# A change to a kernel

A Trainium2 kernel in raw Bass. Each change is traced through the code before it is run; then its result is given, and at the end why.

## The inputs

From the reference program:

~~~python
D_MODEL = 1024
BATCH = 1
SEQ = 512
DEPTH = 1
GRID_W = 64
CTX_LEN = 256
RET_HEADS = 4
RET_QK_DIM = 128
RET_V_DIM = 256
RET_CHUNK = 128
ROPE_THETA = 10000.0
RET_QK_W = RET_HEADS * RET_QK_DIM
RET_V_W = RET_HEADS * RET_V_DIM
SGU_GROUPS = 4
SGU_CHUNK = 128
SGU_WIDTH = 1024
N_EXPERTS = 16
EC_CAPACITY_FACTOR = 2
D_EXPERT = 1024
LN_EPS = 1e-6
DEEPNORM_ALPHA = (2.0 * DEPTH) ** 0.25
DEEPNORM_BETA = (8.0 * DEPTH) ** -0.25
IN_WIDTHS = (RET_QK_W, RET_QK_W, RET_V_W, RET_V_W, SGU_WIDTH, SGU_WIDTH, D_MODEL, D_MODEL)
IN_OFFSETS = tuple(sum(IN_WIDTHS[:i + 1]) for i in range(len(IN_WIDTHS) - 1))
D_IN = sum(IN_WIDTHS)
kernel_name = "hybrid_retention_sgu_ecmoe_dit"
~~~

The reference program's inputs, by name, type and shape:

~~~text
x: float32 [1, 512, 1024]
c: float32 [1, 1024]
ctx: float32 [1, 256, 1024]
c_ctx: float32 [1024]
w_ada: float32 [1, 1024, 6144]
b_ada: float32 [1, 6144]
w_in: float32 [1, 1024, 7168]
b_in: float32 [1, 7168]
ret_decay_f: float32 [1, 4]
ret_decay_b: float32 [1, 4]
ret_gn_w: float32 [1, 1024]
ret_gn_b: float32 [1, 1024]
sgu_ln_w: float32 [1, 1024]
sgu_ln_b: float32 [1, 1024]
sgu_w: float32 [1, 4, 128, 128]
sgu_b: float32 [1, 4, 128]
w_pa: float32 [1, 1024, 1024]
w_pb: float32 [1, 1024, 1024]
w_o: float32 [1, 1024, 1024]
b_o: float32 [1, 1024]
ln1_w: float32 [1, 1024]
ln1_b: float32 [1, 1024]
w_router: float32 [1, 1024, 16]
b_router: float32 [1, 16]
w_gate: float32 [1, 16, 1024, 1024]
w_up: float32 [1, 16, 1024, 1024]
w_down: float32 [1, 16, 1024, 1024]
ln2_w: float32 [1, 1024]
ln2_b: float32 [1, 1024]
~~~

## The kernel

This version passes the check below. Parts that the changes do not touch are left out, as marked.

~~~python
from contextlib import ExitStack
import numpy as np
import concourse.bass as bass
from concourse import mybir
F32 = mybir.dt.float32
F32R = mybir.dt.float32r
ALU = mybir.AluOpType
ACT = mybir.ActivationFunctionType
AX_X = mybir.AxisListType.X
P = 128
BANKS = 8
BANK = 512
# ... lines 13 to 24 left out
        self.number, self.bank, self.drainer = {}, {}, {}
        self.names, self.turn = [], 0
    def add(self, name, drainer, bank=None, banks=BANKS):
        if bank is None:
            bank = self.turn % banks
            self.turn = bank + 1
        self.number[name] = len(self.names) + 1
        self.bank[name], self.drainer[name] = bank, drainer
        self.names.append(name)
# ... lines 34 to 40 left out
def shape_constants(seq, heads_dim):
# ... lines 42 to 56 left out
    rope = np.stack([both, turn, both * scale, turn * scale], 1).astype(np.float32)
    return table, np.ascontiguousarray(rope.reshape(seq // P, P, 4, heads_dim))
def mixer_and_experts(nc, t):
    x_d, ctx_d, out_d = t["x"], t["ctx"], t["out"]
    _, SEQ, D = x_d.shape
    CTX = ctx_d.shape[1]
    HEADS = t["ret_decay_f"].shape[1]
    D_IN = t["w_in"].shape[2]
    NE = t["w_gate"].shape[1]
    FE = t["w_gate"].shape[3]
    DK = 128
    DV = t["ret_gn_w"].shape[1] // HEADS
    QW, VW = HEADS * DK, HEADS * DV
    GROUPS = t["sgu_w"].shape[1]
    T, C, K = SEQ // P, CTX // P, D // P
    CAP = CAPACITY_FACTOR * SEQ // NE
    PAIRS = NE // 2
    CHUNKS = 12
    assert (T, C, K, CAP, QW, VW, FE) == (4, 2, 8, 64, 512, 1024, 1024)
    OFF_Q, OFF_K, OFF_V = 0, QW, 2 * QW
    OFF_G = OFF_V + VW
    OFF_U, OFF_VS, OFF_GA, OFF_GB = OFF_G + VW, OFF_G + VW + D, OFF_G + VW + 2 * D, OFF_G + VW + 3 * D
    assert OFF_GB + D == D_IN
    w_in, w_pa, w_pb, w_o = (t[n][0] for n in ("w_in", "w_pa", "w_pb", "w_o"))
    GROUP_LIST = [("k", w_in, OFF_K), ("q", w_in, OFF_Q), ("v0", w_in, OFF_V), ("v1", w_in, OFF_V + 512),
# ... lines 82 to 86 left out
    ORDER = [g[0] for g in GROUP_LIST]
    number_of = {name: i for i, name in enumerate(ORDER)}
# ... lines 89 to 91 left out
    J = Jobs()
# ... lines 93 to 98 left out
    J.turn = 0
# ... lines 100 to 124 left out
    for half in range(2):
# ... lines 126 to 130 left out
    J.add("swT", "act")
    group_jobs("vs0")
    group_jobs("vs1")
    for half in range(2):
        group_jobs(f"u{half}")
        for c in range(4 * half, 4 * half + 4):
            J.add(("sp", c), "dve")
    for i in range(8):
# ... lines 139 to 149 stand in the diff
    raw_uses = [("ada", k) for k in range(K)]
    rows_left = [("row", n) for n in range(2 * K)]
    raw_uses += [(ORDER[0], 0), (ORDER[0], 1)]
    for gi, g in enumerate(ORDER):
        if gi + 1 < len(ORDER):
            raw_uses += [(ORDER[gi + 1], 0), (ORDER[gi + 1], 1)]
# ... lines 156 to 159 left out
    with ExitStack() as ctx:
        small_at = [SBUF_START]
        def small(name, shape, dt=F32):
# ... lines 163 to 167 left out
        def at(kib, name, shape, dt=F32):
            return nc.alloc_sbuf_tensor_at(name, list(shape), dt, offset=place(kib))
        def sem(name):
            return ctx.enter_context(nc.semaphore(name))
        ps = ctx.enter_context(nc.psum_tensor("banks", [P, BANKS, BANK], F32))
        ident_slots = small("ident_slots", [P, P + 64 + 4])
# ... lines 174 to 177 left out
        vec_rows = small("vec_rows", [80, P])
# ... lines 179 to 195 left out
        decay = small("decay", [P, 2 * HEADS])
        decay_w = small("decay_w", [P, 4, 2 * HEADS])
# ... lines 198 to 201 left out
        w_router = small("w_router_s", [P, K, NE])
        b_router = small("b_router_s", [NE, 1])
# ... lines 204 to 210 left out
        w_hi = at(32, "w_hi", [P, 2, 2048], F32R)
        w_lo = at(48, "w_lo", [P, 2, 2048], F32R)
        h_hi = at(64, "h_hi", [P, K, SEQ], F32R)
        h_lo = at(80, "h_lo", [P, K, SEQ], F32R)
        x_in = at(96, "x_in", [P, T + C, D])
# ... lines 216 to 220 left out
        tables = at(202, "tables", [P, 6 * P])
# ... lines 222 to 226 left out
        b_row = at(160, "b_row", [P, 2 * QW + VW])
        rope = at(168, "rope", [P, T, 4, DK])
# ... lines 229 to 246 left out
        mod_rows = at(152, "mod_rows", [P, 4 * D])
# ... lines 248 to 259 left out
        b_o = at(112, "b_o_s", [P, D])
        ln_rows = at(200, "ln_rows", [P, 2, D])
        ln_tmp = at(144, "ln_tmp", [P, 2, D])
        h2 = at(112, "h2", [P, T, D])
# ... lines 264 to 271 left out
        RING = 8
# ... lines 273 to 284 left out
        ln2_rows = at(64, "ln2_rows", [P, 2, D])
        raw_landed = [sem(f"raw_landed{i}") for i in range(RAW)]
        ring_landed = [sem(f"ring_landed{i}") for i in range(RING)]
        vec_landed = sem("vec_landed")
        x_landed = [sem(f"x_landed{i}") for i in range(T + C)]
        ident_landed = sem("ident_landed")
        tables_landed = sem("tables_landed")
        decay_landed = sem("decay_landed")
        b_row_landed = sem("b_row_landed")
        rope_landed = sem("rope_landed")
        router_landed = sem("router_landed")
# ... lines 296 to 301 left out
        b_o_landed = sem("b_o_landed")
        ln1_landed = sem("ln1_landed")
        ln2_landed = sem("ln2_landed")
# ... lines 305 to 314 left out
        ada_used = sem("ada_used")
# ... lines 316 to 318 left out
        hi_made = sem("hi_made")
        lo_made = sem("lo_made")
        half_used = sem("half_used")
        exp_in = sem("exp_in")
# ... lines 323 to 334 left out
        y_made = sem("y_made")
        rows_summed = sem("rows_summed")
        w_applied = sem("w_applied")
# ... lines 338 to 343 stand in the diff
        acc_scaled = sem("acc_scaled")
        h2_split = sem("h2_split")
        out_ready = sem("out_ready")
# ... lines 347 to 349 left out
        chunk_used = sem("chunk_used")
# ... lines 351 to 356 left out
        def wait_full(eng, job):
            eng.wait_ge(bank_full, J.full(job))
        def wait_drained(eng, job):
            eng.wait_ge(drained_by[J.drainer[job]], J.drained(job))
        def bank(job):
            return ps[:, J.bank[job], :]
        def last_job(g):
            return (g, T + C - 1) if g in WITH_CTX else (g, 3)
        def wait_raw(eng, use):
            n = raw_at[use]
# ... lines 367 to 372 stand in the diff
            if half == 0:
                eng.wait_ge(half_used, gi)
            else:
                wait_full(eng, last_job(ORDER[gi - 1]))
        vec = nc.vector
        act_e = nc.scalar
        pool_e = nc.gpsimd
        block = ctx.enter_context(nc.Block())
        expert_w = [t[n].rearrange("l e (c k p) f -> (l e) c p k f", k=2, p=P) for n in ("w_gate", "w_up", "w_down")]
# ... lines 382 to 387 stand in the diff
                    was, was_part = raw_uses[n - RAW]
                    if was == "ada":
                        sp.wait_ge(ada_used, was_part + 1)
# ... lines 391 to 397 stand in the diff
                elif kind == "row":
                    k, side = part % K, part // K
                    sp.dma_start(slot, w_ada[k * P:(k + 1) * P, 2 * D * (1 + side):2 * D * (2 + side)])\
                        .then_inc(raw_landed[n % RAW], 16)
                else:
                    _, w, first = GROUP_LIST[number_of[kind]]
                    rows = w[part * 4 * P:(part + 1) * 4 * P, first:first + 512].rearrange("(k p) n -> p k n", p=P)
                    sp.dma_start(slot.rearrange("p (k n) -> p k n", k=4), rows).then_inc(raw_landed[n % RAW], 16)
            def load_chunk(i, c):
                pair, m = c // CHUNKS, c % CHUNKS
                for e in range(2):
                    sp.dma_start(ring[c % RING][:, e, :, :], expert_w[m // 4][4 * i + (2 * pair + e), m % 4])\
                        .then_inc(ring_landed[c % RING], 16)
            for c in range(2 * CHUNKS):
                if c == 0:
                    wait_full(sp, ("gb1", 3))
                    sp.wait_ge(ln1_landed, 32)
# ... lines 415 to 421 stand in the diff
                if c >= RING:
                    sp.wait_ge(chunk_used, c - RING + 1)
                load_chunk(0, c)
            with sp.Fori(1, PAIRS // 2) as i:
# ... lines 426 to 431 stand in the diff
                    sp.wait_ge(out_ready, i + 1)
                else:
                    sp.wait_ge(last_ready, 1)
                sp.dma_start(out_v[i], xa[:, i, :]).then_inc(stored, 16)
            sp.wait_ge(stored, 16 * T)
        @block.gpsimd
        def _(pool):
# ... lines 439 to 442 left out
            def rsqrt(out, var, n):
                turn[0] += 1
                pool.wait_ge(var_ready, turn[0])
                pool_e.tensor_scalar(out, var, LN_EPS, None, ALU.add).then_inc(eps_added, 1)
                pool.wait_ge(eps_added, turn[0])
# ... lines 448 to 453 stand in the diff
            pool.wait_ge(rows_zeroed, 1)
            pool.dma_start(mod_rows[0:1, :], t["b_ada"][:, 2 * D:6 * D]).then_inc(rows_started, 16)
            wait_full(pool, ("oT", 7))
            for j, row in enumerate((t["b_in"][0, OFF_VS:OFF_VS + D], t["sgu_ln_w"][0], t["sgu_ln_b"][0])):
                pool.dma_start(vs_rows[:, j, :], row.partition_broadcast(P)).then_inc(vs_rows_landed, 16)
# ... lines 459 to 465 left out
                    pool_e.tensor_tensor(vs_s[:, i - 1, :], vs_s[:, i - 1, :], vs_rows[:, 2, :], ALU.add)\
                        .then_inc(vs_made, 1)
# ... lines 468 to 476 stand in the diff
                rsqrt(l_rstd[:, 2 * i:2 * i + 1], l_moments[:, 2 * i, 1:2], 1)
            def h2_rsqrt(i):
# ... lines 479 to 482 left out
            def h2_shift(i):
                pool.wait_ge(sc_applied, i + 1)
                pool_e.tensor_tensor(h2[:, i, :], h2[:, i, :], mod_rows[:, D:2 * D], ALU.add).then_inc(h2_made, 1)
            pool.wait_ge(ln1_landed, 32)
            for i in range(T + 2):
                if i < T:
# ... lines 489 to 495 stand in the diff
            wait_full(pool, ("wo1", 3))
# ... lines 497 to 505 stand in the diff
                if i >= 1:
                    pool.wait_ge(w_applied, T + i)
                    pool_e.tensor_tensor(xa[:, i - 1, :], xa[:, i - 1, :], ln2_rows[:, 1, :], ALU.add)\
                        .then_inc(out_ready, 1)
        @block.scalar
        def _(act):
            pieces = ((0, t["c"][0]), (8, t["c_ctx"]), (16, t["b_ada"][0, 0:2 * D]), (32, t["b_in"][0, OFF_G:OFF_G + 2 * D]),
                      (48, t["b_in"][0, OFF_GA:OFF_GA + 2 * D]), (64, t["ret_gn_w"][0]), (72, t["ret_gn_b"][0]))
# ... lines 514 to 532 stand in the diff
            act_e.activation(cols[:, :], bank("cols")[:, 0:80], ACT.Copy).then_inc(act_drained, 1)
            for i in range(T + C):
                for h in range(2):
                    wait_full(act, ("xT", i, h))
                    act_e.activation(xn_t[:, 4 * h:4 * h + 4, i * P:(i + 1) * P],
                                     bank(("xT", i, h)).rearrange("p (k n) -> p k n", k=4), ACT.Copy)\
                        .then_inc(act_drained, 1)
            def high_part(gi, half):
                use = (ORDER[gi], half)
                wait_raw(act, use)
                wait_weights_free(act, gi, half)
                act_e.activation(w_hi[:, half, :], raw_slot(use), ACT.Copy).then_inc(hi_made, 1)
            wait_full(act, "modrow")
            act_e.activation(mod_t[:, :], bank("modrow"), ACT.Copy).then_inc(act_drained, 1)
            wait_drained(act, "mod")
            wait_drained(act, ("xT", T + C - 1, 1))
            for k in range(K):
                if k >= 2:
                    act.wait_ge(h_split, k - 1)
# ... lines 552 to 560 stand in the diff
                act.wait_ge(exp_in, 2)
                act_e.activation(zeta[:, :, :], zeta_arg[:, :, :], ACT.Exp).then_inc(exp_out, 1)
                act.wait_ge(tables_landed, 16)
                for s in range(2):
                    for h in range(HEADS):
                        act_e.activation(xi[:, s, h, :], tables[:, (4 + s) * P:(5 + s) * P], ACT.Exp,
                                         scale=log_gamma[:, s * HEADS + h:s * HEADS + h + 1]).then_inc(exp_out, 1)
                for h in range(HEADS):
                    act_e.activation(mask[:, h, :], tables[:, 0:P], ACT.Exp,
# ... lines 570 to 572 left out
            def retention():
                def transposed(h):
                    for name, dst in (("qT", q_t), ("kT", k_t)):
                        wait_full(act, (name, h))
                        act_e.activation(dst[:, h % 2, :], bank((name, h)), ACT.Copy).then_inc(act_drained, 1)
                def first_state(h):
                    wait_full(act, ("kv0", h))
                    act_e.activation(state[:, :, 0, :], bank(("kv0", h)).rearrange("p (s v) -> p s v", s=2),
                                     ACT.Copy).then_inc(act_drained, 1)
# ... lines 582 to 584 left out
                for h in range(HEADS):
# ... lines 586 to 589 left out
                    for j in range(2):
                        wait_full(act, ("o", h, j))
                        act_e.activation(o_s[:, 2 * j:2 * j + 2, h * DV:(h + 1) * DV],
                                         bank(("o", h, j)).rearrange("p (n v) -> p n v", n=2),
                                         ACT.Copy).then_inc(act_drained, 1)
# ... lines 595 to 597 left out
            def drain(g):
                half = int(g[-1])
                for j in range(4):
# ... lines 601 to 605 left out
                    elif g in ("pa0", "pa1"):
                        act_e.activation(ya[:, c, :], bank((g, j)), ACT.Copy).then_inc(act_drained, 1)
                    elif g in ("pb0", "pb1"):
# ... lines 609 to 612 left out
                        act_e.activation(pb_s[:, j, :], bank((g, j)), ACT.Copy).then_inc(act_drained, 1)
# ... lines 614 to 618 left out
                    else:
# ... lines 620 to 623 left out
                        first = 48 if g.startswith("ga") else 56
                        act_e.activation(gate_s[:, n % 2, :], bank((g, j)), ACT.Sigmoid,
                                         bias=cols[:, first + c:first + c + 1]).then_inc(act_drained, 1)
            def gelu_vs(half):
                for i in range(T):
                    wait_drained(act, (f"vs{half}", i))
                    v = vs_s[:, i, half * 512:(half + 1) * 512]
                    act_e.activation(v, v, ACT.Gelu_apprx_tanh).then_inc(gelu_done, 1)
# ... lines 632 to 666 left out
            act.wait_ge(router_landed, 32)
# ... lines 668 to 674 left out
            wait_drained(act, "lgT")
            act_e.activation(logits[:, :, :], logits[:, :, :], ACT.Exp).then_inc(exp_out, 1)
            wait_full(act, "affT")
            act_e.activation(aff_t[:, :], bank("affT")[0:NE, :], ACT.Copy).then_inc(act_drained, 1)
            for i in range(T):
                act_e.activation(h2_hi[:, i, :], h2[:, i, :], ACT.Copy).then_inc(h2_copied, 1)
            for i in range(T):
                act_e.activation(xa[:, i, :], xa[:, i, :], ACT.Copy, scale=ALPHA).then_inc(acc_scaled, 1)
            def pair_of_experts(i, pair):
# ... lines 684 to 688 left out
                for h in range(2):
                    act.wait_ge(pair_full, full + (3 + h))
                    act_e.activation(xs[:, 4 * h:4 * h + 4, :], ps[:, 2 + h, :].rearrange("p (k n) -> p k n", k=4),
                                     ACT.Copy).then_inc(pair_act, 1)
                act.wait_ge(pair_full, full + 5)
                act_e.activation(sel_t[:, :], ps[:, 6, :], ACT.Copy).then_inc(pair_act, 1)
                act.wait_ge(chunk_used, 24 * i + (12 * pair + 4))
                for h in range(2):
                    act_e.activation(silu_s[:, h * 512:(h + 1) * 512], ps[:, h, :], ACT.Silu).then_inc(pair_act, 1)
                for h in range(2):
                    act.wait_ge(pair_full, full + (7 + h))
                    act_e.activation(hid_t[:, 4 * h:4 * h + 4, :], ps[:, 4 + h, :].rearrange("p (k n) -> p k n", k=4),
                                     ACT.Copy).then_inc(pair_act, 1)
# ... lines 702 to 711 left out
        def _(dve):
            steps = [0]
            def step(ins):
                steps[0] += 1
                ins.then_inc(dve_step, 1)
                dve.wait_ge(dve_step, steps[0])
# ... lines 718 to 724 left out
            def normalise(dst, src, mo, rs):
                groups_of_var[0] += 1
                dve.wait_ge(rstd_ready, groups_of_var[0])
                return vec.tensor_scalar(dst, src, mo[:, 0:1], rs, ALU.subtract, ALU.mult)
# ... lines 729 to 732 left out
            for i in range(T + C + 1):
                if i < T + C:
                    dve.wait_ge(x_landed[i], 16)
                    moments_of(x_in[:, i, :], stats[:, i, :, :], moments[:, i, :])
# ... lines 737 to 746 stand in the diff
                step(vec.reciprocal(s2, s))
                step(vec.tensor_tensor(s, y, s2, ALU.mult))
                step(vec.tensor_tensor(s2, s, s, ALU.mult))
                step(vec.tensor_scalar(q, s2, 1.0 / 17.0, None, ALU.mult))
                for n in (15, 13, 11, 9, 7, 5, 3):
                    step(vec.scalar_tensor_tensor(q, q, 1.0 / n, s2, ALU.add, ALU.mult))
                step(vec.scalar_tensor_tensor(q, q, 1.0, s, ALU.add, ALU.mult))
                step(vec.tensor_scalar(s, decay[:, :], 0.0, None, ALU.min))
                step(vec.scalar_tensor_tensor(log_gamma[:, :], q, -2.0, s, ALU.mult, ALU.add))
# ... lines 756 to 759 left out
                ins.then_inc(exp_in, 1)
# ... lines 761 to 763 left out
            def masks():
# ... lines 765 to 769 left out
                step(vec.tensor_tensor(back, back, tri_b, ALU.mult))
                vec.tensor_tensor(mask[:, :, :], mask[:, :, :], back, ALU.add).then_inc(masks_made, 1)
            wait_full(dve, "mod")
            step(vec.tensor_tensor(mod[:, :, :].rearrange("p (j b) x -> p b j x", b=4),
                                   bank("mod").rearrange("p (b j x n) -> p b j x n", b=4, j=4, x=2)[:, :, :, :, 0],
                                   cols[:, 16:32].rearrange("p (j b) -> p b j", b=4).unsqueeze(3)
                                   .broadcast_to([P, 4, 4, 2]), ALU.add))
            vec.tensor_scalar(mod[:, 8:16, :], mod[:, 8:16, :], 1.0, None, ALU.add).then_inc(dve_drained, 1)
            def low_part(gi, half):
# ... lines 779 to 785 stand in the diff
                return vec.tensor_tensor(lo, src, hi, ALU.subtract)
            for k in range(K):
                dve.wait_ge(h_made, 2 * k + 2)
                vec.tensor_copy(h_hi[:, k, :], h_tmp[:, k % 2, 0:SEQ])
                step(vec.tensor_copy(hc_hi[:, k, :], h_tmp[:, k % 2, SEQ:]))
# ... lines 791 to 799 stand in the diff
                    if g == "k":
                        dst = k_s[:, j, :] if j < T else kc_s[:, j - T, :]
                        row = b_row[:, OFF_K:OFF_K + QW]
                    elif g == "q":
                        dst, row = q_s[:, j, :], b_row[:, OFF_Q:OFF_Q + QW]
                    else:
                        lo = 512 * int(g[1])
                        dst = v_s[:, j, lo:lo + 512] if j < T else vc_s[:, j - T, lo:lo + 512]
                        row = b_row[:, OFF_V + lo:OFF_V + lo + 512]
                    wait_full(dve, (g, j))
                    vec.tensor_tensor(dst, bank((g, j)), row, ALU.add).then_inc(dve_drained, 1)
            def turn(z, which, g):
                dve.wait_ge(rope_landed, 16)
# ... lines 813 to 826 left out
            def weigh_keys(h):
                cut = slice(h * DK, (h + 1) * DK)
# ... lines 829 to 907 left out
                    vec.scalar_tensor_tensor(acc, raw_slot(("row", m)), cols[:, k:k + 1], acc,
                                             ALU.mult, ALU.add).then_inc(rows_summed, 1)
            def gate_retention(half):
                for j in range(4):
# ... lines 912 to 914 left out
                    vec.tensor_tensor(ya[:, c, :], ya[:, c, :], gate_s[:, c % 2, :], ALU.mult).then_inc(gated, 1)
# ... lines 916 to 921 left out
            def vs_normalised():
                for i in range(T + 1):
# ... lines 924 to 926 left out
                    if i >= 1:
                        v = vs_s[:, i - 1, :]
                        step(normalise(v, v, v_moments[:, i - 1, :], v_rstd[:, i - 1:i]))
                        vec.tensor_tensor(v, v, vs_rows[:, 1, :], ALU.mult).then_inc(vs_scaled, 1)
            def gated_spatial(c):
# ... lines 932 to 935 left out
                wait_full(dve, ("sp", c))
# ... lines 937 to 940 left out
                wait_drained(dve, ("sp", c))
# ... lines 942 to 944 left out
            def mixed(half):
                for j in range(4):
# ... lines 947 to 955 left out
                    vec.tensor_tensor(y_lo[:, c, :], prod[:, c % 2, :], y_hi[:, c, :], ALU.subtract).then_inc(y_made, 1)
            def residual():
                dve.wait_ge(b_o_landed, 16)
                wait_drained(dve, ("row", 7))
# ... lines 960 to 964 left out
            def mixed_out(g, i):
                half = int(g[-1])
                cut = slice(half * 512, (half + 1) * 512)
                wait_full(dve, (g, i))
                vec.tensor_tensor(ln_tmp[:, i % 2, cut], bank((g, i)), mod_rows[:, cut], ALU.mult)\
                    .then_inc(dve_drained, 1)
                wait_drained(dve, (g, i))
                step(vec.tensor_tensor(xa[:, i, cut], xa[:, i, cut], ln_tmp[:, i % 2, cut], ALU.add))
            def ln_stats(n, src):
                moments_of(src, l_stats[:, n, :, :], l_moments[:, n, :])
            def ln_bias(n):
                groups_of_var[0] += 1
                dve.wait_ge(rstd_ready, groups_of_var[0])
                vec.scalar_tensor_tensor(l_nmr[:, n:n + 1], l_moments[:, n, 0:1], -1.0, l_rstd[:, n:n + 1],
                                         ALU.mult, ALU.mult).then_inc(nmr_made, 1)
            def ln1_scaled(i):
                dve.wait_ge(ln1_landed, 32)
                dve.wait_ge(normed, LATE.index(2 * i) + 1)
# ... lines 983 to 989 stand in the diff
                if gi + 1 < len(ORDER):
                    low_part(gi + 1, 0)
# ... lines 992 to 1000 left out
                    gate_retention(int(g[-1]))
                if g in ("gb0", "gb1"):
# ... lines 1003 to 1010 stand in the diff
                    log_gammas()
                    turn(k_s, 1, "k")
                if g == "q":
# ... lines 1014 to 1022 left out
                if g == "vs1":
                    vs_normalised()
                if g in ("u0", "u1"):
# ... lines 1026 to 1032 stand in the diff
                    ln_stats(2 * i, xa[:, i, :])
                if 1 <= i <= T:
                    dve.wait_ge(b_applied, i)
# ... lines 1036 to 1044 left out
            wait_full(dve, "lgT")
            lg = bank("lgT")[:, 0:T * NE].rearrange("p (t e) -> p t e", t=T)
            step(vec.tensor_reduce(soft[:, 0, :], lg, AX_X, ALU.max))
            vec.tensor_tensor(logits[:, :, :], lg, soft[:, 0, :].unsqueeze(2).broadcast_to([P, T, NE]),
                              ALU.subtract).then_inc(dve_drained, 1)
# ... lines 1050 to 1052 left out
            vec.tensor_tensor(aff[:, :, :], logits[:, :, :], soft[:, 2, :].unsqueeze(2).broadcast_to([P, T, NE]),
                              ALU.mult).then_inc(exp_in, 1)
# ... lines 1055 to 1062 left out
            vec.tensor_scalar(rank[:, :], rank[:, :], -1.0, None, ALU.add).then_inc(exp_in, 1)
# ... lines 1064 to 1068 left out
            def expert_outputs(i, pair):
# ... lines 1070 to 1078 left out
                dve.wait_ge(chunk_used, 24 * i + (12 * pair + 8))
                for h in range(2):
                    dve.wait_ge(pair_act, act_side + (6 + h))
                    vec.tensor_tensor(hid[:, h * 512:(h + 1) * 512], ps[:, 2 + h, :],
                                      silu_s[:, h * 512:(h + 1) * 512], ALU.mult).then_inc(pair_dve, 1)
                dve.wait_ge(chunk_used, 24 * i + (12 * pair + 12))
                dve.wait_ge(pair_dve, own + 4)
                for h in range(2):
                    cut = slice(h * 512, (h + 1) * 512)
                    vec.scalar_tensor_tensor(ye[:, cut], ps[:, 6 + h, :], gate_col[:, 0:1],
                                             mod_rows[:, 3 * D + h * 512:3 * D + (h + 1) * 512],
                                             ALU.mult, ALU.mult).then_inc(pair_dve, 1)
                for h in range(2):
                    cut = slice(h * 512, (h + 1) * 512)
                    dve.wait_ge(pair_act, act_side + (10 + h))
                    vec.tensor_tensor(ye_lo[:, cut], ye[:, cut], ye_hi[:, cut], ALU.subtract).then_inc(pair_dve, 1)
# ... lines 1095 to 1110 left out
            dve.wait_ge(ln2_landed, 32)
            for i in range(T + 1):
                if i < T:
                    for h in range(2):
                        add_outputs(PAIRS // 2 - 1, 1, 2 * i + h)
                    dve.wait_ge(pair_dve, 16 * (PAIRS - 1) + 8 + 2 * (i + 1))
# ... lines 1117 to 1122 left out
            step(ln2_scaled(T - 1))
            vec.tensor_tensor(xa[:, T - 1, :], xa[:, T - 1, :], ln2_rows[:, 1, :], ALU.add).then_inc(last_ready, 1)
        @block.tensor
        def _(pe):
            mm, flip = nc.tensor.matmul, nc.tensor.transpose
            def begin(job):
                if J.before(job):
                    wait_drained(pe, J.before(job))
            pe.wait_ge(ident_landed, 16)
            pe.wait_ge(vec_landed, 16 * 7)
            pe.wait_ge(silu_c, 1)
            begin("cols")
            flip(bank("cols")[:, 0:80], vec_rows[:, :], ident[0:80, 0:80]).then_inc(bank_full, 1)
            wait_drained(pe, "cols")
            pe.wait_ge(c_spread, 1)
            def modulation(k):
                wait_raw(pe, ("ada", k))
                w = raw_slot(("ada", k))
# ... lines 1141 to 1143 left out
                ins.then_inc(ada_used, 1)
# ... lines 1145 to 1156 left out
            pe.wait_ge(ada_used, K)
# ... lines 1158 to 1163 left out
            def product(job, a_hi, a_lo, b_hi, b_lo, first, last):
                o = bank(job)
                mm(o, a_hi, b_hi, start=first, stop=False)
                mm(o, a_hi, b_lo, start=False, stop=False)
                return mm(o, a_lo, b_hi, start=False, stop=last)
            def group(g, hi, lo, ready=None):
# ... lines 1170 to 1178 stand in the diff
                        for j, job in enumerate(jobs):
                            if k == 0:
                                begin(job)
                            cut = slice(j * P, (j + 1) * P)
                            if g in WIDE:
                                ins = product(job, w[0][:, cut], w[1][:, cut], hi[:, k, :], lo[:, k, :],
# ... lines 1185 to 1187 left out
                            else:
                                cut = slice((j - T) * P, (j - T + 1) * P)
# ... lines 1190 to 1208 left out
            def states(h):
                pe.wait_ge(kz_made, h + 1)
                wait_drained(pe, ("v1", T + C - 1))
                cut = slice(h * DV, (h + 1) * DV)
# ... lines 1213 to 1226 left out
                for n in range(T):
                    cut = slice(n * P, (n + 1) * P)
                    ins = mm(bank(("sc", h))[:, cut], k_t[:, h % 2, cut], q_t[:, h % 2, cut], start=True, stop=True)
                ins.then_inc(bank_full, 1)
            def outputs(h):
                wait_drained(pe, ("sc", h))
                pe.wait_ge(q_made, h + 1)
                for j in range(2):
                    begin(("o", h, j))
                    for n in (2 * j, 2 * j + 1):
                        o = bank(("o", h, j))[:, (n % 2) * DV:(n % 2 + 1) * DV]
                        cut = slice(n * P, (n + 1) * P)
# ... lines 1239 to 1291 left out
            group("pb1", s_hi, s_lo)
# ... lines 1293 to 1295 left out
            def out_tile(g, j, half):
                cut = slice(j * P, (j + 1) * P)
                for k in range(4 * half, 4 * half + 4):
# ... lines 1299 to 1327 stand in the diff
                        ins = flip(bank(("h2T", i, h))[:, k * P:(k + 1) * P],
                                   h2[:, i, (4 * h + k) * P:(4 * h + k + 1) * P], ident)
                    ins.then_inc(bank_full, 1)
                begin(("lg", i))
                for k in range(K):
                    if k % 4 == 0:
                        wait_drained(pe, ("h2T", i, k // 4))
                    ins = mm(bank(("lg", i))[0:NE, 0:P], w_router[:, k, :], h2_t[:, i % 2, k, :],
# ... lines 1336 to 1338 left out
            for i in range(T):
                wait_drained(pe, ("lg", i))
# ... lines 1341 to 1343 left out
            pe.wait_ge(exp_in, 3)
# ... lines 1345 to 1348 left out
            pe.wait_ge(exp_in, 4)
# ... lines 1350 to 1353 left out
            def pair_of_experts(i, pair):
# ... lines 1355 to 1374 left out
                def expert_product(first_chunk, first_bank, operand, ready):
                    for c in range(first_chunk, first_chunk + 4):
                        g = CHUNKS * pair + c
                        pe.wait_ge(ring_landed[g % RING], 96 * i + 32 * (g // RING + 1))
# ... lines 1379 to 1388 left out
                        ins.then_inc(chunk_used, 1)
# ... lines 1390 to 1414 left out
def kernel(**inputs):
# ... lines 1416 to 1424 left out
    shape_table, rope = shape_constants(seq, 128)
# ... lines 1426 to 1432 left out
~~~

## The check

Each version is built for the chip and then run in the instruction-level simulator with its race detector on. The run must end, and the outputs must be finite and agree with the reference within bounds. A version can fail by a data race, a semaphore race, a deadlock, NaN or inf, wrong values, a read of memory that it has not written, or a refusal by the build. The simulator fills memory that was never written with NaN and refuses most reads of bytes that still belong to an earlier tile.

## Change 1, to the kernel above

~~~diff
--- before.py
+++ after.py
@@ -139,11 +139,12 @@
         J.add(("row", i), "act")
     for g in ("pb0", "gb0", "pb1", "gb1", "wo0", "wo1"):
         group_jobs(g)
+    early = [J.bank["wo0", j] for j in range(T)]
     for i in range(T):
         for h in range(2):
-            J.add(("h2T", i, h), "act")
-        J.add(("lg", i), "act")
-    J.add("lgT", "dve")
+            J.add(("h2T", i, h), "act", bank=early[h])
+        J.add(("lg", i), "act", bank=early[2 + i % 2])
+    J.add("lgT", "dve", bank=early[0])
     J.add("affT", "act")
     J.add("posT", "dve")
     RAW = 3
@@ -338,6 +339,7 @@
         b_applied = sem("b_applied")
         sc_applied = sem("sc_applied")
         h2_made = sem("h2_made")
+        h2_last = sem("h2_last")
         nmr_made = sem("nmr_made")
         normed = sem("normed")
         h2_copied = sem("h2_copied")
@@ -367,6 +369,8 @@
             eng.wait_ge(raw_landed[n % RAW], 16 * (n // RAW + 1))
         def raw_slot(use):
             return raw[:, raw_at[use] % RAW, :]
+        def parts(gi, half):
+            return 4 * (half + 1) if gi == 0 else K + 2 * (gi - 1) + half + 1
         def wait_weights_free(eng, gi, half):
             if gi == 0:
                 return
@@ -382,6 +386,8 @@
         @block.sync
         def _(sp):
             w_ada = t["w_ada"][0]
+            sp.dma_start(ident_slots[:, :], t["shape_table"][:, 0:P + 68]).then_inc(ident_landed, 16)
+            sp.wait_ge(vec_landed, 16)
             for n, use in enumerate(raw_uses):
                 kind, part = use
                 if n >= RAW:
@@ -391,7 +397,7 @@
                     elif was == "row":
                         sp.wait_ge(rows_summed, was_part + 1)
                     else:
-                        sp.wait_ge(lo_made, 2 * number_of[was] + was_part + 1)
+                        sp.wait_ge(lo_made, parts(number_of[was], was_part))
                 slot = raw_slot(use)
                 if kind == "ada":
                     sp.dma_start(slot, w_ada[part * P:(part + 1) * P, 0:2 * D]).then_inc(raw_landed[n % RAW], 16)
@@ -415,7 +421,8 @@
                 if c == 3:
                     wait_full(sp, ("wo1", 3))
                 if c == 6:
-                    sp.wait_ge(h2_made, T)
+                    sp.wait_ge(h2_made, T - 1)
+                    sp.wait_ge(h2_last, 1)
                 if c == 7:
                     sp.wait_ge(h2_split, T)
                     wait_full(sp, ("h2T", T - 1, 1))
@@ -426,6 +433,9 @@
                 for c in range(2 * CHUNKS):
                     sp.wait_ge(chunk_used, 2 * CHUNKS * i + (c - RING + 1))
                     load_chunk(i, c)
+            sp.wait_ge(chunk_used, CHUNKS * PAIRS - RING + 1)
+            for j, row in enumerate((t["ln2_w"][0], t["ln2_b"][0])):
+                sp.dma_start(ln2_rows[:, j, :], row.partition_broadcast(P)).then_inc(ln2_landed, 16)
             out_v = out_d.rearrange("b (t p) d -> (b t) p d", p=P)
             for i in range(T):
                 if i < T - 1:
@@ -448,6 +458,15 @@
                 pool_e.tensor_tensor(out, out, powers[:, 0:n], ALU.pow).then_inc(rstd_ready, 1)
             for i in range(T + C):
                 rsqrt(rstd[:, i:i + 1], moments[:, i, 1:2], 1)
+            pool.wait_ge(ada_used, K - 2)
+            pool.dma_start(tables[:, :], t["shape_table"][:, P + 68:]).then_inc(tables_landed, 16)
+            pool.dma_start(decay[:, 0:HEADS], t["ret_decay_f"][0].partition_broadcast(P)).then_inc(decay_landed, 16)
+            pool.dma_start(decay[:, HEADS:], t["ret_decay_b"][0].partition_broadcast(P)).then_inc(decay_landed, 16)
+            pool.dma_start(b_row[:, :], t["b_in"][0, 0:OFF_G].partition_broadcast(P)).then_inc(b_row_landed, 16)
+            pool.dma_start(rope[:, :, :, :].rearrange("p t a d -> p t (a d)"),
+                           t["rope"].rearrange("t p a d -> p t (a d)")).then_inc(rope_landed, 16)
+            pool.dma_start(w_router[:, :, :], t["w_router"][0].rearrange("(k p) e -> p k e", p=P)).then_inc(router_landed, 16)
+            pool.dma_start(b_router[:, :], t["b_router"].rearrange("o e -> e o")).then_inc(router_landed, 16)
             rsqrt(o_rstd[:, :], o_moments[:, :, 1], T * HEADS)
             wait_full(pool, ("oT", 3))
             pool_e.memset(mod_rows[:, :], 0.0).then_inc(rows_zeroed, 1)
@@ -468,9 +487,10 @@
             pool.wait_ge(vs_made, T)
             pool.dma_start(sgu_b[:, :, :].rearrange("p g q -> p (g q)"),
                            t["sgu_b"][0].rearrange("g q -> (g q)").partition_broadcast(P)).then_inc(sgu_b_landed, 16)
+            wait_full(pool, ("pb1", 3))
+            pool.dma_start(b_o[:, :], t["b_o"][0].partition_broadcast(P)).then_inc(b_o_landed, 16)
             pool.wait_ge(y_made, K)
             pool.dma_start(xa[:, :, :], x_d[0].rearrange("(t p) d -> p t d", p=P)).then_inc(xa_landed, 16)
-            pool.dma_start(b_o[:, :], t["b_o"][0].partition_broadcast(P)).then_inc(b_o_landed, 16)
             for j, row in enumerate((t["ln1_w"][0], t["ln1_b"][0])):
                 pool.dma_start(ln_rows[:, j, :], row.partition_broadcast(P)).then_inc(ln1_landed, 16)
             def ln1_rsqrt(i):
@@ -489,7 +509,7 @@
                     ln1_rsqrt(i)
                 if 1 <= i <= T:
                     h2_rsqrt(i - 1)
-                if i >= 2:
+                if 2 <= i <= T:
                     h2_shift(i - 2)
                 if i < T:
                     ln1_bias(i)
@@ -497,9 +517,6 @@
             for i in range(T):
                 pool.wait_ge(h2_copied, i + 1)
                 pool_e.tensor_tensor(h2_lo[:, i, :], h2[:, i, :], h2_hi[:, i, :], ALU.subtract).then_inc(h2_split, 1)
-            pool.wait_ge(chunk_used, CHUNKS * PAIRS - RING + 1)
-            for j, row in enumerate((t["ln2_w"][0], t["ln2_b"][0])):
-                pool.dma_start(ln2_rows[:, j, :], row.partition_broadcast(P)).then_inc(ln2_landed, 16)
             pool.wait_ge(ln2_landed, 32)
             for i in range(T):
                 rsqrt(l_rstd[:, 2 * T + i:2 * T + i + 1], l_moments[:, 2 * T + i, 1:2], 1)
@@ -514,19 +531,9 @@
             for first, v in pieces:
                 n = v.shape[0] // P
                 act.dma_start(vec_rows[first:first + n, :], v.rearrange("(r n) -> r n", n=P)).then_inc(vec_landed, 16)
-            act.dma_start(x_in[:, 0, :], x_d[0, 0:P, :]).then_inc(x_landed[0], 16)
-            act.dma_start(ident_slots[:, :], t["shape_table"][:, 0:P + 68]).then_inc(ident_landed, 16)
-            for i in range(1, T + C):
+            for i in range(T + C):
                 src = x_d[0, i * P:(i + 1) * P, :] if i < T else ctx_d[0, (i - T) * P:(i - T + 1) * P, :]
                 act.dma_start(x_in[:, i, :], src).then_inc(x_landed[i], 16)
-            act.dma_start(tables[:, :], t["shape_table"][:, P + 68:]).then_inc(tables_landed, 16)
-            act.dma_start(decay[:, 0:HEADS], t["ret_decay_f"][0].partition_broadcast(P)).then_inc(decay_landed, 16)
-            act.dma_start(decay[:, HEADS:], t["ret_decay_b"][0].partition_broadcast(P)).then_inc(decay_landed, 16)
-            act.dma_start(b_row[:, :], t["b_in"][0, 0:OFF_G].partition_broadcast(P)).then_inc(b_row_landed, 16)
-            act.dma_start(rope[:, :, :, :].rearrange("p t a d -> p t (a d)"),
-                          t["rope"].rearrange("t p a d -> p t (a d)")).then_inc(rope_landed, 16)
-            act.dma_start(w_router[:, :, :], t["w_router"][0].rearrange("(k p) e -> p k e", p=P)).then_inc(router_landed, 16)
-            act.dma_start(b_router[:, :], t["b_router"].rearrange("o e -> e o")).then_inc(router_landed, 16)
             act.wait_ge(vec_landed, 16 * len(pieces))
             act_e.activation(vec_rows[0:16, :], vec_rows[0:16, :], ACT.Silu).then_inc(silu_c, 1)
             wait_full(act, "cols")
@@ -552,9 +559,10 @@
                 for j, (lo, hi) in enumerate(((0, SEQ), (SEQ, SEQ + CTX))):
                     act_e.activation(h_tmp[:, k % 2, lo:hi], xn_t[:, k, lo:hi], ACT.Identity,
                                      scale=mod[:, 8 + k, j:j + 1], bias=mod[:, k, j:j + 1]).then_inc(h_made, 1)
-                if k == 2:
-                    high_part(0, 0)
-            high_part(0, 1)
+                if k % 4 == 0:
+                    wait_raw(act, (ORDER[0], k // 4))
+                cut = slice((k % 4) * 512, (k % 4 + 1) * 512)
+                act_e.activation(w_hi[:, k // 4, cut], raw_slot((ORDER[0], k // 4))[:, cut], ACT.Copy).then_inc(hi_made, 1)
             def exps():
                 act.wait_ge(exp_in, 1)
                 act_e.activation(decay_w[:, 1, :], decay_w[:, 0, :], ACT.Exp).then_inc(exp_out, 1)
@@ -737,10 +745,10 @@
                 if i >= 1:
                     normalise(x_in[:, i - 1, :], x_in[:, i - 1, :], moments[:, i - 1, :],
                               rstd[:, i - 1:i]).then_inc(x_normed, 1)
-            dve.wait_ge(decay_landed, 32)
-            step(vec.tensor_scalar(decay_w[:, 2, :], decay[:, :], -1.0, None, ALU.mult))
-            vec.tensor_tensor(decay_w[:, 0, :], decay[:, :], decay_w[:, 2, :], ALU.min).then_inc(exp_in, 1)
             def log_gammas():
+                dve.wait_ge(decay_landed, 32)
+                step(vec.tensor_scalar(decay_w[:, 2, :], decay[:, :], -1.0, None, ALU.mult))
+                vec.tensor_tensor(decay_w[:, 0, :], decay[:, :], decay_w[:, 2, :], ALU.min).then_inc(exp_in, 1)
                 dve.wait_ge(exp_out, 1)
                 y, s, s2, q = (decay_w[:, j, :] for j in (1, 2, 3, 0))
                 step(vec.tensor_scalar(s, y, 2.0, None, ALU.add))
@@ -779,7 +787,7 @@
                 use = (ORDER[gi], half)
                 wait_raw(dve, use)
                 wait_weights_free(dve, gi, half)
-                dve.wait_ge(hi_made, 2 * gi + half + 1)
+                dve.wait_ge(hi_made, parts(gi, half))
                 vec.tensor_tensor(w_lo[:, half, :], raw_slot(use), w_hi[:, half, :], ALU.subtract).then_inc(lo_made, 1)
             def split(hi, lo, src):
                 step(vec.tensor_copy(hi, src))
@@ -791,9 +799,12 @@
                 vec.tensor_tensor(h_lo[:, k, :], h_tmp[:, k % 2, 0:SEQ], h_hi[:, k, :], ALU.subtract)
                 vec.tensor_tensor(hc_lo[:, k, :], h_tmp[:, k % 2, SEQ:], hc_hi[:, k, :], ALU.subtract)\
                     .then_inc(h_split, 1)
-                if k == 2:
-                    low_part(0, 0)
-            low_part(0, 1)
+                cut = slice((k % 4) * 512, (k % 4 + 1) * 512)
+                if k % 4 == 0:
+                    wait_raw(dve, (ORDER[0], k // 4))
+                dve.wait_ge(hi_made, k + 1)
+                vec.tensor_tensor(w_lo[:, k // 4, cut], raw_slot((ORDER[0], k // 4))[:, cut], w_hi[:, k // 4, cut],
+                                  ALU.subtract).then_inc(lo_made, 1)
             def add_bias(g):
                 dve.wait_ge(b_row_landed, 16)
                 for j in range(T + (C if g in WITH_CTX else 0)):
@@ -983,7 +994,12 @@
                 vec.tensor_tensor(xa[:, i, :], xa[:, i, :], ln_rows[:, 0, :], ALU.mult).then_inc(w_applied, 1)
             def h2_scaled(i):
                 dve.wait_ge(normed, LATE.index(2 * i + 1) + 1)
-                vec.tensor_tensor(h2[:, i, :], h2[:, i, :], mod_rows[:, 2 * D:3 * D], ALU.mult).then_inc(sc_applied, 1)
+                ins = vec.tensor_tensor(h2[:, i, :], h2[:, i, :], mod_rows[:, 2 * D:3 * D], ALU.mult)
+                if i < T - 1:
+                    ins.then_inc(sc_applied, 1)
+                else:
+                    step(ins)
+                    vec.tensor_tensor(h2[:, i, :], h2[:, i, :], mod_rows[:, D:2 * D], ALU.add).then_inc(h2_last, 1)
             for gi, g in enumerate(ORDER):
                 if g == "g0":
                     o_moments_made()
@@ -1003,8 +1019,6 @@
                     mixed(int(g[-1]))
                 if g == "wo0":
                     residual()
-                    for i in range(T - 1):
-                        mixed_out(g, i)
                 if gi + 1 < len(ORDER) and g != "v1":
                     low_part(gi + 1, 1)
                 if g == "k":
@@ -1026,7 +1040,8 @@
                     for c in range(4 * int(g[1]), 4 * int(g[1]) + 4):
                         gated_spatial(c)
                 if g == "wo0":
-                    mixed_out(g, T - 1)
+                    for i in range(T):
+                        mixed_out(g, i)
             for i in range(T + 2):
                 if i < T:
                     mixed_out("wo1", i)
@@ -1170,9 +1185,12 @@
                 gi = number_of[g]
                 jobs = [(g, j) for j in range(4 + (C if g in WITH_CTX else 0))]
                 for half in range(2):
-                    pe.wait_ge(lo_made, 2 * gi + half + 1)
+                    if gi:
+                        pe.wait_ge(lo_made, parts(gi, half))
                     for kk in range(4):
                         k = 4 * half + kk
+                        if gi == 0:
+                            pe.wait_ge(lo_made, k + 1)
                         if ready:
                             ready(k)
                         w = [x[:, half, kk * 512:(kk + 1) * 512] for x in (w_hi, w_lo)]
@@ -1299,29 +1317,32 @@
                     w = [x[:, half, (k % 4) * 512:(k % 4 + 1) * 512] for x in (w_hi, w_lo)]
                     ins = product((g, j), y_hi[:, k, cut], y_lo[:, k, cut], w[0], w[1], k == 0, k == K - 1)
                 return ins
-            pe.wait_ge(lo_made, 2 * number_of["wo0"] + 1)
+            pe.wait_ge(lo_made, parts(number_of["wo0"], 0))
             for k in range(4):
                 y_ready(k)
             for j in range(T):
                 begin(("wo0", j))
                 ins = out_tile("wo0", j, 0)
             ins.then_inc(half_used, 1)
-            pe.wait_ge(lo_made, 2 * number_of["wo0"] + 2)
+            pe.wait_ge(lo_made, parts(number_of["wo0"], 1))
             for k in range(4, K):
                 y_ready(k)
             for j in range(T):
                 out_tile("wo0", j, 1).then_inc(bank_full, 1)
-            pe.wait_ge(lo_made, 2 * number_of["wo1"] + 1)
+            pe.wait_ge(lo_made, parts(number_of["wo1"], 0))
             for j, half in ((0, 0), (1, 0), (0, 1), (1, 1), (2, 0), (2, 1), (3, 0), (3, 1)):
                 if half == 0:
                     begin(("wo1", j))
                     out_tile("wo1", j, 0)
                 else:
-                    pe.wait_ge(lo_made, 2 * number_of["wo1"] + 2)
+                    pe.wait_ge(lo_made, parts(number_of["wo1"], 1))
                     out_tile("wo1", j, 1).then_inc(bank_full, 1)
             pe.wait_ge(router_landed, 32)
             for i in range(T):
-                pe.wait_ge(h2_made, i + 1)
+                if i < T - 1:
+                    pe.wait_ge(h2_made, i + 1)
+                else:
+                    pe.wait_ge(h2_last, 1)
                 for h in range(2):
                     begin(("h2T", i, h))
                     for k in range(4):
~~~

### Trace

1. The diff, hunk by hunk.
- Jobs: `h2T`, `lg` and `lgT` get banks taken from `wo0`.
- New semaphore `h2_last`; new count function `parts`.
- SP: takes the `ident_slots` load, then `sp.wait_ge(vec_landed, 16)`; the raw-slot reuse wait uses `parts`.
- SP, expert phase: chunk 6 waits on `h2_made` and `h2_last`; SP takes the two `ln2_rows` loads.
- Pool: takes seven constant loads after `ada_used`; `b_o` load moved earlier; `h2_shift` runs for three tiles; `ln2` loads removed.
- ACT: those loads removed; group 0 `w_hi` made in eight pieces.
- DVE: decay start moved into `log_gammas`; `w_lo` in eight pieces; last `h2` shift done here; `wo0` drains moved.
- PE: waits on `lo_made` renumbered; wait for `h2_last`.

2. Counts of `parts`. For gi = 0 it gives 4 and 8; for gi = 1 it gives 9 and 10; for gi = 2, 11 and 12. ACT raises `hi_made` once per k, eight times, then once per later half. DVE raises `lo_made` the same way. DVE at k waits `hi_made` k+1, so k = 0 needs 1, k = 4 needs 5, k = 7 needs 8. PE in group 0 waits `lo_made` k+1. All agree. Whether a left-out line still waits on the old numbers cannot be seen.

3. Can ACT and DVE block each other in that k loop? ACT at k waits `h_split` k−1, which DVE raises in its trip k−2. DVE at k waits `h_made` 2k+2, then `hi_made` k+1, both from ACT's trip k. For k = 2, ACT needs DVE's trip 0, which needs only ACT's trip 0. No cycle exists. The slices run 0:512 to 1536:2048 in each half, so both halves are filled exactly.

4. Raw slots. Eight `ada` uses come first, so `("k",0)` is use 8, slot 2, and `("k",1)` is use 9, slot 0. Use 8 needs `ada_used` 6 and use 9 needs 7, both raised by PE before ACT passes `wait_drained(act, "mod")`. Reuse of slot 2 waits for `lo_made` 4, after all four reads by DVE; each DVE read follows the ACT read through `hi_made`. This closes.

5. Banks. `h2T` sits on early[0] and early[1], `lg` alternates early[2] and early[3]. `begin` waits for the drain of `J.before(job)`. The first users follow `wo0`, drained by DVE; later users follow each other through ACT drains. An explicit bank does not change `self.turn`, so `affT` and `posT` take whatever banks the turn gives after `wo1`. Could `affT` land on `lgT`'s bank while it is read? `pe.wait_ge(exp_in, 3)` precedes `affT`, and DVE raises that only after both reads of `lg`. The order of job names is unchanged, so `bank_full` numbers still match PE's order.

6. The moved `wo0` drains. DVE now runs `low_part(wo1, 1)` first, which waits for `("wo0", 3)` full. PE fills that after `lo_made` for `wo0`, made one group earlier, with no need of any `wo0` drain. `wo1` starts only on its own `begin` and on `lo_made`. No cycle appears, and the drain order remains wo0 0 to 3, then wo1.

7. The last `h2` tile. `h2_made` now ends at 3 = T−1, and `sc_applied` ends at 3. Pool's trips i = 2, 3, 4 shift tiles 0, 1, 2. For tile 3, DVE multiplies under `step`, which waits for completion, then adds with `h2_last`. PE waits for it, and SP waits for both counts before chunk 6. ACT's copies of `h2` follow `affT`, which follows PE's reads. Pool's `h2_lo` follows `h2_copied`. The in-place add has a valid order.

8. `log_gammas` with the decay start inside. DVE raises the first `exp_in` after `low_part(1, 1)`. ACT's `exps` waits for 1 and then for 2; the second increment already came from `log_gammas`, after the same `low_part`. So any ACT order that could reach 2 also reaches 1. The `exp_out` 1 wait follows the `exp_in` increment. No new cycle.

9. Pool loads. Pool waits for `ada_used` 6, which PE raises without needing these constants. Each destination keeps its semaphore: two increments for `decay_landed` and `router_landed`, consumed at 32; one for tables, `b_row` and rope, consumed at 16. `mod_rows` at 152 overlaps `b_row` at 160, but Pool's memset still follows `("oT", 3)`.

10. `b_o` at 112 is now loaded after `("pb1", 3)` instead of after `y_made` K. Which buffer ends its life at 112 to 116 KiB is in left-out lines, so overlap there is undecided. No deadlock: PE's `pb1` does not wait on `b_o`.

11. `ln2_rows`: SP waits `chunk_used` 12·8 − 8 + 1 = 89, so chunk 88, the last user of ring slot 0, is finished. That is the same threshold as before, now on the issuing queue; Pool and DVE read after 32. This closes.

12. The new start of SP: `sp.wait_ge(vec_landed, 16)`. Which increment meets it? ACT issues seven loads with no wait between them:
`act.dma_start(vec_rows[first:first + n, :], ...).then_inc(vec_landed, 16)`.
The full count is 112. The other readers wait for all of it: `act.wait_ge(vec_landed, 16 * len(pieces))` and `pe.wait_ge(vec_landed, 16 * 7)`. SP alone waits for 16, with up to seven transfers in flight on one semaphore.

13. Does the queue order those increments? The Trainium skill's DMA page says completion is not in order per issuing engine. It also says that a wait on a shared semaphore can be met by a later transfer's increments, and advises one semaphore per in-flight slot. The pieces have 8, 8, 16, 16, 16, 8 and 8 rows, and their completion order is not fixed. The first piece can meet the wait, or the second, or a mix of single-engine increments. No line orders piece two after piece one has landed.

14. Is anything read on the strength of that wait? SP next loads `w_ada` into raw slots and never touches `vec_rows`. The wait therefore acts only as pacing, and values cannot go wrong through it. The memory stays ordered by the full waits on ACT and PE. The semaphore itself, however, has a wait that different increments can meet, which the check names as a failure in its own right. Elsewhere among the printed loads and stores, waits cover every outstanding increment (`stored` at 64, `ln1_landed` at 32) or each load in flight has its own semaphore (`x_landed[i]`, `raw_landed[n % RAW]`).

15. Weighing. Counts, banks, `h2_last` and the ln2 move close on printed lines. The `b_o` overlap is undecided. The partial wait on `vec_landed` comes at the start of the kernel, and the seven unordered increments are there on every schedule. The forecast is a semaphore race at that wait; what remains for a pass is that the detector treats one queue's transfers as ordered, or ignores a wait that guards no data.

Verdict before the run: it fails with a semaphore race (chance of passing: 25 in 100).

### Result

The version failed with a semaphore race.

~~~text
SemaphoreRace: SP (I-169) waits for semaphore $111 vec_landed >= 16, which can be met by Activation (I-740) (incremented it to 16) and also by Activation (I-745) (incremented it to 96): on hardware the wait may pass after either.
~~~

## Trying a fix

Steps 12 to 14 found this fault: the message's `vec_landed >= 16` is SP's new `sp.wait_ge(vec_landed, 16)`, met by I-740 reaching 16 or by I-745 reaching 96. The repair tried here counts all seven transfers, 112; the other printed partial counts show no second such wait.

~~~diff
--- before.py
+++ after.py
@@ -388,5 +388,5 @@
             w_ada = t["w_ada"][0]
             sp.dma_start(ident_slots[:, :], t["shape_table"][:, 0:P + 68]).then_inc(ident_landed, 16)
-            sp.wait_ge(vec_landed, 16)
+            sp.wait_ge(vec_landed, 16 * 7)
             for n, use in enumerate(raw_uses):
                 kind, part = use
~~~

At 112 every increment of `vec_landed` is needed, so no other set can meet the wait, and SP still paces its `w_ada` loads behind the vector pieces. ACT issues all seven without waiting on SP, so no deadlock follows. The earlier stop may have hidden a second fault: the overlap of `b_o` at 112 KiB, or a left-out reader of the renumbered counts or moved banks. Those risks keep the chance below certainty. Chance of passing: 80 in 100.

The patched version passed the check.

The run confirms that the wait for all seven transfers passes the check; the patched version was not run on a chip. It cures the ambiguity, since no part of the increments can meet 112. It gives up the overlap of SP's first `w_ada` loads with the later vector transfers, an order that no data needs. A semaphore of its own for the first piece, with the full waits adjusted, is another place to mend.

## Why change 1 failed

The rule that decides: where only DMAs increment a semaphore, an increment that a wait does not count is safe only when it is ordered after the wait or after the increments that the wait counted. The message shows it broken, and the Trainium skill's DMA page gives the reason, completion out of order. Before the change both printed waits asked for the full count.

On a chip the wait only paces SP. By the printed code a chip would see only different timing (not run), so only the checker objects.

The trace in hindsight. The forecast was right. Steps 12 and 13 decided it, and step 14 rightly separated the harmless memory from the guilty semaphore.

Step 15's doubts are settled for this wait: the detector neither takes one queue's transfers as ordered nor ignores a wait that guards no data.

Step 10 left the early `b_o` load undecided on left-out lines. The patched version keeps that load and passed, which settles it for the check. The same run met no fault in the renumbered counts, the moved banks or the `exp_in` order of step 8, though it tested none of these hunks alone.

To carry over. When a change adds a wait on a semaphore that several in-flight DMAs increment, compare its value with the sum of all of them. With nothing ordering the transfers, anything less than the full count can be met by different ones, even if the wait is only for pacing.
